# A change to a kernel

A Trainium2 kernel in Tile. Each change is traced through the code before it is run; then its result is given, and at the end why.

## The inputs

From the reference program:

~~~python
D_MODEL = 1024
BATCH = 1
SEQ = 1024
DEPTH = 1
N_MEM = 256
SB_HEADS = 8
SB_HEAD_DIM = 64
SB_WIDTH = SB_HEADS * SB_HEAD_DIM
ML_HEADS = 4
ML_HEAD_DIM = 128
ML_WIDTH = ML_HEADS * ML_HEAD_DIM
ML_CONV = 4
ML_CHUNK = 128
XA_HEADS = 4
XA_HEAD_DIM = 128
XA_WIDTH = XA_HEADS * XA_HEAD_DIM
N_BRANCH = 3
D_FF = 2816
FF_CONV = 3
Q_BLOCK = 128
EPS = 1e-6
IN_SIZES = (SB_WIDTH, SB_WIDTH, SB_WIDTH, ML_WIDTH, ML_WIDTH, ML_WIDTH, ML_WIDTH,
            ML_HEADS, ML_HEADS, XA_WIDTH, N_BRANCH * D_MODEL)
IN_TOTAL = sum(IN_SIZES)
kernel_name = 'stickbreak_mlstm_memxattn_convffn_hybrid'
_drawn_inputs = setup_inputs
def setup_inputs(seed: int = 0) -> dict:
    key = jax.random.key(seed)
    ks = jax.random.split(key, 24)
    def nrm(k, shape, scale):
        return jax.random.normal(k, shape, jnp.float32) * scale
    def gain(k, shape):
        return 1.0 + 0.02 * jax.random.normal(k, shape, jnp.float32)
    return {
        'x': nrm(ks[0], (BATCH, SEQ, D_MODEL), 1.0),
        'mem': nrm(ks[1], (BATCH, N_MEM, D_MODEL), 1.0),
        'g_mix': gain(ks[2], (DEPTH, D_MODEL)),
        'w_in': nrm(ks[3], (DEPTH, D_MODEL, IN_TOTAL), D_MODEL ** -0.5),
        'ml_conv_w': nrm(ks[4], (DEPTH, ML_CONV, 2 * ML_WIDTH), ML_CONV ** -0.5),
        'ml_conv_b': nrm(ks[5], (DEPTH, 2 * ML_WIDTH), 0.01),
        'ml_b_i': nrm(ks[6], (DEPTH, ML_HEADS), 0.1),
        'ml_b_f': jnp.linspace(3.0, 6.0, ML_HEADS, dtype=jnp.float32)[None, :] + nrm(ks[7], (DEPTH, ML_HEADS), 0.1),
        'ml_g_out': gain(ks[8], (DEPTH, ML_HEADS, ML_HEAD_DIM)),
        'g_mem': gain(ks[9], (DEPTH, D_MODEL)),
        'w_mem_kv': nrm(ks[10], (DEPTH, D_MODEL, 2 * XA_WIDTH), D_MODEL ** -0.5),
        'xa_g_q': gain(ks[11], (DEPTH, XA_HEAD_DIM)),
        'xa_g_k': gain(ks[12], (DEPTH, XA_HEAD_DIM)),
        'w_sb_out': nrm(ks[13], (DEPTH, SB_WIDTH, D_MODEL), SB_WIDTH ** -0.5),
        'w_ml_out': nrm(ks[14], (DEPTH, ML_WIDTH, D_MODEL), ML_WIDTH ** -0.5),
        'w_xa_out': nrm(ks[15], (DEPTH, XA_WIDTH, D_MODEL), XA_WIDTH ** -0.5),
        'w_o': nrm(ks[16], (DEPTH, D_MODEL, D_MODEL), D_MODEL ** -0.5),
        'g_ffn': gain(ks[17], (DEPTH, D_MODEL)),
        'w_up': nrm(ks[18], (DEPTH, D_MODEL, 2 * D_FF), D_MODEL ** -0.5),
        'ff_conv_w': nrm(ks[19], (DEPTH, FF_CONV, 2 * D_FF), FF_CONV ** -0.5),
        'ff_conv_b': nrm(ks[20], (DEPTH, 2 * D_FF), 0.01),
        'w_down': nrm(ks[21], (DEPTH, D_FF, D_MODEL), D_FF ** -0.5),
    }
def setup_inputs(seed=0):
    import zlib
    import numpy as np
    out = dict(_drawn_inputs(seed))
    spreads = {}
    factors = {'g_mix': 4.01,
     'ml_conv_b': 64.0,
     'ml_b_i': 200.0,
     'ml_g_out': 96.2,
     'g_mem': 8.0,
     'xa_g_q': 8.0,
     'xa_g_k': 8.0,
     'g_ffn': 13.711,
     'ff_conv_b': 27.327}
    for name, (base, spread) in spreads.items():
        noise = np.random.default_rng([zlib.crc32(name.encode()), seed]).standard_normal(out[name].shape)
        drawn = base * np.exp(spread * noise) if base else spread * noise
        out[name] = __import__('jax').numpy.asarray(drawn.astype(out[name].dtype))
    for name, factor in factors.items():
        out[name] = (out[name] * factor).astype(out[name].dtype)
    return out
~~~

## The kernel

This version passes the check below.

~~~python
import math
from contextlib import ExitStack
import concourse.bass as bass
import concourse.tile as tile
from concourse import mybir
from concourse.masks import make_identity
from concourse._compat import with_exitstack
F32 = mybir.dt.float32
F32R = mybir.dt.float32r
AF = mybir.ActivationFunctionType
ALU = mybir.AluOpType
AX = mybir.AxisListType
PSUM = bass.MemoryType.PSUM
DRAM = bass.MemoryType.DRAM
P = 128
D = 1024
S = 1024
HALF = 512
KT = D // P
NMEM = 256
SBH, SBD = 8, 64
MLH, MLD = 4, 128
XAH, XAD = 4, 128
DFF = 2816
NF = DFF // P
NCH = S // P
EPS = 1e-6
NG = 4
NEG = -1.0
C_GMIX, C_GMEM, C_GFFN, C_CW, C_CB, C_GOUT, C_GQ, C_GK, C_FW, C_FB, C_BI, C_BF, C_END = (
    0, 8, 16, 24, 56, 64, 68, 69, 70, 202, 246, 247, 248)
T_SBQ, T_SBK, T_MLQ, T_MLK, T_MLO, T_XAQ, T_GATE = 0, 4, 8, 12, 16, 20, 24
@with_exitstack
def tile_hybrid_layer(ctx: ExitStack, tc: tile.TileContext, xT, memT, vecs, w_t, w_n, w_kv, w_if,
                      w_br, w_o, w_up, w_dn, outT):
    nc = tc.nc
    const = ctx.enter_context(tc.tile_pool(name="const", bufs=1))
    sb = ctx.enter_context(tc.tile_pool(name="sb", bufs=1))
    mx = ExitStack()
    mlp = mx.enter_context(tc.tile_pool(name="mlp", bufs=1))
    ps = ctx.enter_context(tc.tile_pool(name="ps", bufs=2, space=PSUM))
    dr = ctx.enter_context(tc.tile_pool(name="dr", bufs=1, space=DRAM))
    uid = [0]
    def nm(s):
        uid[0] += 1
        return f"{s}_{uid[0]}"
    BUFS = {"h": 16, "pg": 16, "sf": 8, "raw": 2, "whi": 2, "wlo": 2, "hf": 6, "me": 2,
            "mw": 8, "sm": 22, "px": 2, "x2": 4}
    late = [None]
    def T(shape, tag, dt=F32, bufs=None):
        pool = {"mw": mlp, "mst": mlp, "ga": mlp, "gm": mlp,  "px": late[0]}.get(tag, sb)
        return pool.tile(shape, dt, tag=tag, name=nm(tag), bufs=bufs or BUFS[tag])
    def page(tag="pg", dt=F32):
        return T([P, S], tag, dt)
    def half(dt=F32):
        return T([P, HALF], "hf", dt)
    def sf(n=HALF):
        return T([P, n], "sf")
    def small(n, p=P):
        return T([p, n], "sm")
    def bank(tag):
        return ps.tile([P, HALF], F32, tag=tag, name=nm("ps_" + tag), bufs=2)
    def dtile(shape, name):
        return dr.tile(shape, F32, tag=name, name=name)
    def hs(h):
        return slice(h * HALF, (h + 1) * HALF)
    def ts(t):
        return slice(t * P, (t + 1) * P)
    ident = const.tile([P, P], F32, tag="ident", name="ident")
    make_identity(nc, ident)
    ones = const.tile([P, P], F32, tag="ones", name="ones")
    nc.vector.memset(ones, 1.0)
    ones_r = const.tile([P, 2], F32R, tag="ones_r", name="ones_r")
    nc.vector.tensor_copy(ones_r, ones[:, :2])
    nhalf = const.tile([P, 8], F32, tag="nhalf", name="nhalf")
    nc.vector.memset(nhalf, -0.5)
    vec = const.tile([P, C_END], F32, tag="vec", name="vec")
    def col(i, n=1):
        return vec[:, i:i + n]
    def split(src, hi, lo, eng=None):
        nc.scalar.activation(hi, src, AF.Copy)
        (eng or nc.vector).tensor_sub(lo, src, hi.bitcast(F32))
    def wsplit(src, tag=None, eng=None):
        raw = T([P, S], "raw")
        nc.sync.dma_start(raw, src)
        hi = T([P, S], tag or "whi", F32R)
        lo = T([P, S], tag or "wlo", F32R)
        split(raw, hi, lo, eng)
        return hi, lo
    def mm3(out, lh, ll, rh, rl, start, stop):
        nc.tensor.matmul(out, lh, rh, start=start, stop=False)
        nc.tensor.matmul(out, lh, rl, start=False, stop=False)
        nc.tensor.matmul(out, ll, rh, start=False, stop=stop)
    def rstd_cols(ps_cols, n, width):
        c = small(8)[:, :n]
        nc.vector.tensor_scalar(c, ps_cols, 1.0 / width, EPS, op0=ALU.mult, op1=ALU.add)
        r = small(8)[:, :n]
        nc.gpsimd.tensor_tensor(r, c, nhalf[:, :n], op=ALU.pow)
        return r
    def rstd_rows(acc, n):
        nt = n // P
        pc = bank("tr")
        for t in range(nt):
            nc.tensor.matmul(pc[:, t:t + 1], acc[:, ts(t)], ones[:, :1], start=True, stop=True)
        return spread(rstd_cols(pc[:, :nt], nt, D), nt)
    def spread(r, nt):
        n = nt * P
        dg = half()
        for t in range(nt):
            nc.vector.tensor_scalar(dg[:, ts(t)], ident, r[:, t:t + 1], None, op0=ALU.mult)
        pb = bank("tr")
        nc.tensor.matmul(pb[:, :n], ones, dg[:, :n], start=True, stop=True)
        return pb[:, :n]
    def norm_split(src, g, rows, hi, lo, eng=None):
        n = src.shape[-1]
        t = half()[:, :n]
        nc.vector.scalar_tensor_tensor(t, src, g, rows, op0=ALU.mult, op1=ALU.mult)
        split(t, hi, lo, eng)
    nc.sync.dma_start(vec, vecs)
    mraw = [page() for _ in range(2)]
    mh = [page(dt=F32R) for _ in range(2)]
    ml = [page(dt=F32R) for _ in range(2)]
    for i in range(2):
        nc.sync.dma_start(mraw[i].rearrange("p (k m) -> p k m", k=4),
                          memT[4 * i:4 * i + 4].rearrange("k p m -> p k m"))
        for k in range(4):
            c = slice(k * NMEM, (k + 1) * NMEM)
            g = col(C_GMEM + 4 * i + k)
            nc.scalar.activation(mh[i][:, c], mraw[i][:, c], AF.Copy, scale=g)
            nc.vector.scalar_tensor_tensor(ml[i][:, c], mraw[i][:, c], g, mh[i][:, c].bitcast(F32),
                                           op0=ALU.mult, op1=ALU.subtract)
    gqk = const.tile([P, 1], F32, tag="gqk", name="gqk")
    nc.vector.tensor_mul(gqk, col(C_GQ), col(C_GK))
    xkv_d = dtile([XAH, P, 2, NMEM], "xkv_d")
    def mem_stats():
        for i in range(2):
            nc.scalar.activation(mraw[i], mraw[i], AF.Square)
        a, b = mraw
        nc.vector.tensor_add(a, a, b)
        nc.vector.tensor_add(a[:, :512], a[:, :512], a[:, 512:])
        nc.vector.tensor_add(a[:, :256], a[:, :256], a[:, 256:512])
        pc = bank("tr")
        for t in range(2):
            nc.tensor.matmul(pc[:, t:t + 1], a[:, ts(t)], ones[:, :1], start=True, stop=True)
        return rstd_cols(pc[:, :2], 2, D)
    def mem_mm(which, tag):
        pm = [bank(tag) for _ in range(2)]
        for b in range(4):
            wh, wl = wsplit(w_kv[which, b])
            for m in range(2):
                for kk in range(2):
                    k = 2 * b + kk
                    c = slice((k % 4) * NMEM + m * P, (k % 4) * NMEM + (m + 1) * P)
                    mm3(pm[m], mh[k // 4][:, c], ml[k // 4][:, c], wh[:, hs(kk)], wl[:, hs(kk)],
                        k == 0, k == KT - 1)
        return pm
    def mem_keys(pm, rm):
        for m in range(2):
            ss = small(8)
            kn = half()
            for h in range(XAH):
                nc.scalar.activation(kn[:, ts(h)], pm[m][:, ts(h)], AF.Square, scale=rm[:, m:m + 1],
                                     accum_out=ss[:, h:h + 1])
            r = rstd_cols(ss[:, :XAH], XAH, XAD)
            for h in range(XAH):
                nc.vector.tensor_scalar(kn[:, ts(h)], pm[m][:, ts(h)], rm[:, m:m + 1], r[:, h:h + 1],
                                        op0=ALU.mult, op1=ALU.mult)
            pt = bank("tr")
            for h in range(XAH):
                nc.tensor.transpose(pt[:, ts(h)], kn[:, ts(h)], ident)
            kt = half()
            nc.vector.tensor_scalar(kt, pt, gqk, None, op0=ALU.mult)
            nc.sync.dma_start(xkv_d[:, :, 0, ts(m)].rearrange("h p m -> p h m"), kt.rearrange("p (h m) -> p h m", h=XAH))
    def mem_values(pm, rm):
        for m in range(2):
            v = half()
            nc.scalar.activation(v, pm[m], AF.Copy, scale=rm[:, m:m + 1])
            nc.sync.dma_start(xkv_d[:, :, 1, ts(m)].rearrange("h p v -> p h v"), v.rearrange("p (h v) -> p h v", h=XAH))
    hh = [page("h", F32R) for _ in range(KT)]
    hl = [page("h", F32R) for _ in range(KT)]
    def x_load(h):
        xr = []
        for i in range(4):
            t = page()
            nc.sync.dma_start(t.rearrange("p (k r) -> p k r", k=2),
                              xT[2 * i:2 * i + 2, :, hs(h)].rearrange("k p r -> p k r"))
            xr += [t[:, hs(0)], t[:, hs(1)]]
        return xr
    def x_norm(h, xr):
        a = None
        for k in range(KT):
            sq = sf()
            nc.scalar.activation(sq, xr[k], AF.Square)
            if a is None:
                a = sq
            else:
                nc.vector.tensor_add(a, a, sq)
        rows = rstd_rows(a, HALF)
        for k in range(KT):
            norm_split(xr[k], col(C_GMIX + k), rows, hh[k][:, hs(h)], hl[k][:, hs(h)],
                       nc.gpsimd if k % 2 else None)
    pk = mem_mm(0, "pj")
    xr = {1: x_load(1)}
    rm = mem_stats()
    x_norm(1, xr[1])
    pv = mem_mm(1, "z")
    xr[0] = x_load(0)
    mem_keys(pk, rm)
    x_norm(0, xr[0])
    mem_values(pv, rm)
    def proj(src, rh, rl, consume, halves=(1, 0), tag="pj"):
        wh, wl = wsplit(src)
        for h in halves:
            p = bank(tag() if callable(tag) else tag)
            for k in range(KT):
                mm3(p, wh[:, ts(k)], wl[:, ts(k)], rh[k][:, hs(h)], rl[k][:, hs(h)], k == 0, k == KT - 1)
            consume(h, p)
    def proj_in(i, consume):
        proj(w_t[i], hh, hl, consume)
    def proj_nat(which, consume):
        ws = [wsplit(w_n[which, b], None if b < 2 else "pg") for b in range(4)]
        for t in range(NCH - 1, -1, -1):
            p = bank("pj")
            for k in range(KT):
                wh, wl = ws[k // 2]
                mm3(p, hh[k][:, ts(t)], hl[k][:, ts(t)], wh[:, hs(k % 2)], wl[:, hs(k % 2)],
                    k == 0, k == KT - 1)
            consume(t, p)
    def sb_qk(p):
        qs = [page(dt=F32R) for _ in range(2)]
        ks = [page(dt=F32R) for _ in range(2)]
        kl = page(dt=F32R)
        A, B = slice(0, 64), slice(64, 128)
        def eq(h, b):
            c = hs(h)
            nc.scalar.activation(qs[0][A, c], b[A], AF.Copy)
            nc.scalar.activation(qs[1][B, c], b[B], AF.Copy)
            nc.vector.tensor_sub(qs[0][B, c], b[A], qs[0][A, c].bitcast(F32))
            nc.vector.tensor_sub(qs[1][A, c], b[B], qs[1][B, c].bitcast(F32))
        def ek(h, b):
            c = hs(h)
            nc.scalar.activation(ks[0][A, c], b[A], AF.Copy)
            nc.scalar.activation(ks[1][B, c], b[B], AF.Copy)
            nc.scalar.activation(ks[0][B, c], b[A], AF.Copy)
            nc.scalar.activation(ks[1][A, c], b[B], AF.Copy)
            nc.vector.tensor_sub(kl[A, c], b[A], ks[0][A, c].bitcast(F32))
            nc.vector.tensor_sub(kl[B, c], b[B], ks[1][B, c].bitcast(F32))
        proj_in(T_SBQ + p, eq)
        proj_in(T_SBK + p, ek)
        return qs, ks, kl
    y_d = [dtile([4, P, S], f"y{b}_d") for b in range(3)]
    def store_y(b, j, h, src_ps):
        t = T([P, HALF], "me")
        nc.scalar.activation(t, src_ps, AF.Copy)
        nc.sync.dma_start(y_d[b][j, :, hs(h)], t)
    def sb_attn(p, st):
        qs, ks, kl = st
        pv = None
        for rb in range(NCH - 1, -1, -1):
            nb = NCH - rb
            if rb % 4 == 3:
                pv = bank("pv")
            prev = [None, None]
            for o in range(0, nb, 4):
                m = min(4, nb - o)
                w = m * P
                c = slice((rb + o) * P, (rb + o) * P + w)
                wt = []
                for a in range(2):
                    q = slice(64 * a, 64 * a + 64)
                    g, f = sf(), sf(HALF + 1)
                    z = bank("z")
                    nc.tensor.matmul(z[:, :w], qs[a][:, ts(rb)], ks[a][:, c], start=True, stop=False)
                    nc.tensor.matmul(z[:, :w], qs[a][q, ts(rb)], kl[q, c], start=False, stop=True)
                    nc.scalar.activation(f[:, 1:w + 1], z[:, :w], AF.Sigmoid, scale=-0.125)
                    nc.scalar.activation(g[:, :w], z[:, :w], AF.Sigmoid, scale=0.125)
                    if o == 0:
                        nc.gpsimd.affine_select(out=f[:, 1:P + 1], in_=f[:, 1:P + 1], pattern=[[1, P]],
                                                compare_op=ALU.is_gt, fill=1.0, base=0, channel_multiplier=-1)
                        nc.gpsimd.affine_select(out=g[:, :P], in_=g[:, :P], pattern=[[1, P]],
                                                compare_op=ALU.is_gt, fill=0.0, base=0, channel_multiplier=-1)
                        nc.vector.memset(f[:, 0:1], 1.0)
                        init = 1.0
                    else:
                        nc.vector.tensor_copy(f[:, 0:1], prev[a])
                        init = f[:, 0:1]
                    nc.vector.tensor_tensor_scan(f[:, 1:w + 1], f[:, 1:w + 1], f[:, 1:w + 1], init,
                                                 op0=ALU.mult, op1=ALU.bypass)
                    nc.vector.tensor_mul(g[:, :w], g[:, :w], f[:, 0:w])
                    prev[a] = f[:, w:w + 1]
                    pt = bank("tr")
                    for j in range(m):
                        nc.tensor.transpose(pt[:, ts(j)], g[:, ts(j)], ident)
                    t = T([P, HALF], ("me", "hf")[a])
                    nc.scalar.activation(t[:, :w], pt[:, :w], AF.Copy)
                    wt.append(t)
                for j in range(m):
                    s = rb + o + j
                    for a in range(2):
                        nc.tensor.matmul(
                            pv[64 * a:64 * a + 64, ts(rb % 4)],
                            sbv[s // 2][:, s % 2, (2 * p + a) * 64:(2 * p + a + 1) * 64],
                            wt[a][:, ts(j)], start=(o + j == 0), stop=(o + j == nb - 1))
            if rb % 4 == 0:
                store_y(0, p, rb // 4, pv)
    st = sb_qk(0)
    sbv = [T([P, 2, HALF], "pg") for _ in range(4)]
    def ev_sbv(t, p):
        nc.scalar.activation(sbv[t // 2][:, t % 2, :], p, AF.Copy)
    proj_nat(0, ev_sbv)
    wraw = T([P, KT, 8], "hf")
    nc.sync.dma_start(wraw, w_if.rearrange("p (k n) -> p k n", n=8))
    wif = T([P, KT, P], "pg", F32R)
    nc.vector.memset(wif.bitcast(F32), 0.0)
    for g in range(2):
        src = wraw[:, :, 4 * g:4 * g + 4]
        hi = wif[:, :, 32 * g:32 * g + 4]
        nc.scalar.activation(hi, src, AF.Copy)
        nc.vector.tensor_sub(wif[:, :, 64 + 32 * g:68 + 32 * g], src, hi.bitcast(F32))
    if_d = dtile([2, MLH, S], "if_d")
    for h in (1, 0):
        p = bank("pj")
        for k in range(KT):
            nc.tensor.matmul(p[:100], wif[:, k, :100], hh[k][:, hs(h)], start=(k == 0), stop=False)
            nc.tensor.matmul(p[:100], wif[:, k, :100], hl[k][:, hs(h)], start=False, stop=(k == KT - 1))
        for g in range(2):
            a, b = half(), half()
            nc.scalar.activation(a[:MLH], p[64 + 32 * g:68 + 32 * g], AF.Copy)
            nc.vector.scalar_tensor_tensor(b[:MLH], p[32 * g:32 * g + 4], vec[:MLH, C_BI + g:C_BI + g + 1],
                                           a[:MLH], op0=ALU.add, op1=ALU.add)
            nc.sync.dma_start(if_d[g, :, hs(h)], b[:MLH])
    R = NCH * MLH
    def rows_tile():
        return T([R, P], "mw")
    gi, gf = rows_tile(), rows_tile()
    for g, t in ((0, gi), (1, gf)):
        nc.sync.dma_start(t, if_d[g].rearrange("h (c t) -> c h t", t=P))
    e = rows_tile()
    nc.scalar.activation(e, gf, AF.Abs)
    nc.scalar.activation(e, e, AF.Exp, scale=-1.0)
    u = rows_tile()
    nc.vector.tensor_scalar(u, e, 1.0, None, op0=ALU.add)
    lu = rows_tile()
    nc.scalar.activation(lu, u, AF.Ln)
    nc.vector.scalar_tensor_tensor(e, u, 1.0, e, op0=ALU.subtract, op1=ALU.subtract)
    nc.vector.reciprocal(u, u)
    nc.vector.tensor_mul(e, e, u)
    nc.vector.tensor_sub(lu, lu, e)
    bcur = rows_tile()
    nc.vector.scalar_tensor_tensor(bcur, gf, 0.0, lu, op0=ALU.min, op1=ALU.subtract)
    def suffix(cur, op):
        s = 1
        while s < P:
            nxt = rows_tile()
            nc.vector.tensor_tensor(nxt[:, :P - s], cur[:, :P - s], cur[:, s:], op=op)
            nc.vector.tensor_copy(nxt[:, P - s:], cur[:, P - s:])
            cur = nxt
            s *= 2
        return cur
    bcum = suffix(bcur, ALU.add)
    ga = T([R, P], "ga", bufs=1)
    nc.vector.tensor_sub(ga, gi, bcum)
    amax = suffix(ga, ALU.max)
    bl_d = dtile([2, R], "bl_d")
    nc.sync.dma_start(bl_d[0].rearrange("(r o) -> r o", o=1), bcum[:, 0:1])
    nc.sync.dma_start(bl_d[1].rearrange("(r o) -> r o", o=1), amax[:, 0:1])
    last = small(16, MLH)
    for g in range(2):
        nc.sync.dma_start(last[:, 8 * g:8 * g + 8].rearrange("h (c o) -> h c o", o=1),
                          bl_d[g].rearrange("(c h o) -> h c o", h=MLH, o=1))
    mp = small(8, MLH)
    nc.vector.memset(mp, 0.0)
    for c in range(NCH - 1, 0, -1):
        nc.vector.tensor_scalar(mp[:, c - 1:c], mp[:, c:c + 1], last[:, 8 + c:9 + c], last[:, c:c + 1],
                                op0=ALU.max, op1=ALU.add)
    mp_d = dtile([NCH, MLH], "mp_d")
    nc.sync.dma_start(mp_d.rearrange("c (h o) -> h c o", o=1), mp.rearrange("h (c o) -> h c o", o=1))
    mprev = small(1, R)
    nc.sync.dma_start(mprev, mp_d.rearrange("c (h o) -> (c h) o", o=1))
    gm = T([R, P], "gm", bufs=1)
    nc.vector.tensor_scalar(gm, amax, mprev, -1.0, op0=ALU.max, op1=ALU.mult)
    ge = rows_tile()
    nc.scalar.activation(ge, gm, AF.Exp, bias=mprev)
    gw = rows_tile()
    nc.scalar.activation(gw, ga, AF.Exp, bias=gm[:, 0:1])
    gfl = rows_tile()
    nc.vector.tensor_sub(gfl, gm, bcum)
    nc.scalar.activation(gfl, gfl, AF.Exp)
    me_d = dtile([2, R, P], "me_d")
    nc.sync.dma_start(me_d[0], gm)
    nc.sync.dma_start(me_d[1], ge)
    pt = bank("tr")
    for i, t in enumerate((ga, gw, gfl)):
        nc.tensor.transpose(pt[:, i * R:(i + 1) * R], t, ident[:R, :R])
    cols = const.tile([P, 3, R], F32, tag="cols", name="cols")
    nc.vector.tensor_copy(cols.rearrange("p a r -> p (a r)"), pt[:, :3 * R])
    for p in range(4):
        sb_attn(p, st)
        if p < 3:
            st = sb_qk(p + 1)
    v_d = dtile([NCH, P, HALF], "v_d")
    def ev_v(t, p):
        v = half()
        nc.scalar.activation(v, p, AF.Copy)
        nc.sync.dma_start(v_d[t], v)
    proj_nat(1, ev_v)
    gate_d = dtile([3 * KT, P, S], "gate_d")
    def gate_out(i, h, src, dst):
        nc.scalar.activation(dst, src, AF.Tanh, scale=0.5)
        nc.sync.dma_start(gate_d[i, :, hs(h)], dst)
    for i in range(NG):
        proj_in(T_GATE + i, lambda h, p, i=i: gate_out(i, h, p, half()))
    cyc = [0, 0]
    BANKS = ["pj", "z", "tr", "pv"]
    def any_bank():
        cyc[1] += 1
        return bank(BANKS[cyc[1] % len(BANKS)])
    def pair(tag):
        t = T([P, 2, HALF], tag, F32R)
        return t[:, 0], t[:, 1]
    def quarter(tag):
        return [pair(tag) for _ in range(4)]
    def qring(src):
        cyc[0] += 1
        t = pair(("whi", "wlo")[cyc[0] % 2])
        split(src, *t)
        return t
    def prod(a, b):
        p = any_bank()
        for k in range(4):
            mm3(p, a[0][:, ts(k)], a[1][:, ts(k)], *b[k], k == 0, k == 3)
        return p
    def pool_op(out, x, y, op):
        nc.gpsimd.tensor_tensor(out, x, y, op=op)
    def seven(tag, w1, w2, x, consume, early=False):
        raw = []
        for w in (w1, w2):
            if tag == "x2":
                raw += [T([P, HALF], tag) for _ in range(2)]
                for i in range(2):
                    nc.sync.dma_start(raw[i - 2], w[:, hs(i)])
            else:
                r = T([P, S], tag)
                nc.sync.dma_start(r, w)
                raw += [r[:, hs(0)], r[:, hs(1)]]
        a1, b1, a2, b2 = raw
        p1 = prod(qring(a1), x["au"])
        e1, c11 = sf()[:, :HALF], sf()[:, :HALF]
        nc.scalar.activation(e1, p1, AF.Copy)
        p2 = prod(qring(b1), x["bu"])
        nc.vector.tensor_add(c11, e1, p2)
        if early:
            s1, s2 = half(), half()
        else:
            sA = T([P, 2, HALF], "pg")
            s1, s2 = sA[:, 0], sA[:, 1]
        pool_op(s1, a2, b2, ALU.add)
        pool_op(s2, s1, a1, ALU.subtract)
        yield
        p5 = prod(qring(s1), x["t1"])
        p6 = prod(qring(s2), x["t2"])
        consume(0, 1, c11)
        u4, c22 = sf()[:, :HALF], sf()[:, :HALF]
        nc.vector.tensor_add(e1, e1, p6)
        nc.vector.tensor_add(u4, e1, p5)
        yield
        sB = T([P, 2, HALF], "pg")
        s3, s4 = sB[:, 0], sB[:, 1]
        pool_op(s3, a1, a2, ALU.subtract)
        p7 = prod(qring(s3), x["t3"])
        nc.vector.tensor_add(e1, e1, p7)
        nc.vector.tensor_add(c22, u4, p7)
        pool_op(s4, b1, s2, ALU.subtract)
        p3 = prod(qring(s4), x["bl"])
        nc.vector.tensor_add(u4, u4, p3)
        consume(0, 0, u4)
        p4 = prod(qring(b2), x["t4"])
        nc.vector.tensor_add(e1, e1, p4)
        consume(1, 1, e1)
        consume(1, 0, c22)
        yield
    RAWS = ["raw", "pg"]
    def halves_of(k0, h):
        return [(hh[k][:, hs(h)], hl[k][:, hs(h)]) for k in range(k0, k0 + 4)]
    gx = {"au": halves_of(0, 1), "bu": halves_of(4, 1), "bl": halves_of(4, 0), "t3": halves_of(0, 0)}
    for n in ("t1", "t2", "t4"):
        gx[n] = quarter("pg")
    def f32(ap):
        return ap.bitcast(F32)
    for k in range(4):
        au, bu, bl, al = (gx[n][k] for n in ("au", "bu", "bl", "t3"))
        t, w = sf()[:, :HALF], sf()[:, :HALF]
        nc.vector.tensor_sub(t, f32(al[0]), f32(au[0]))
        pool_op(w, f32(al[1]), f32(au[1]), ALU.subtract)
        nc.vector.tensor_add(t, t, w)
        split(t, *gx["t1"][k])
        nc.vector.tensor_sub(t, f32(bl[0]), t)
        nc.vector.tensor_add(t, t, f32(bl[1]))
        split(t, *gx["t2"][k])
        nc.vector.tensor_sub(w, f32(bu[0]), t)
        nc.vector.tensor_add(w, w, f32(bu[1]))
        split(w, *gx["t4"][k])
        nc.vector.tensor_sub(t, t, f32(au[0]))
        nc.vector.tensor_sub(t, t, f32(au[1]))
        split(t, *al)
    un = [0]
    def unit(i, j, consume):
        for _ in seven(RAWS[un[0] % 2], w_t[i], w_t[j], gx, consume):
            pass
        un[0] += 1
    gn = [NG]
    def gate_unit():
        i = gn[0]
        gn[0] += 2
        unit(T_GATE + i, T_GATE + i + 1, lambda j, h, c: gate_out(i + j, h, c, c))
    KAP = (0.5, 0.5 / math.sqrt(MLD))
    cw = const.tile([P, 40], F32, tag="cw", name="cw")
    for g in range(2):
        for a, b, n in ((0, C_CW, 16), (32, C_CB, 4)):
            nc.vector.tensor_scalar(cw[:, a + g * n:a + (g + 1) * n], col(b + g * n, n), KAP[g], None,
                                    op0=ALU.mult)
    def conv(h, p, taps, bias, out, halo):
        n = len(taps)
        nc.scalar.activation(out, p, AF.Identity, bias=bias, scale=taps[0])
        for s in range(1, n):
            nc.vector.scalar_tensor_tensor(out[:, :HALF - s], p[:, s:], taps[s], out[:, :HALF - s],
                                           op0=ALU.mult, op1=ALU.add)
        if h == 1:
            nc.vector.tensor_copy(halo[:, :n - 1], p[:, :n - 1])
        else:
            for s in range(1, n):
                nc.vector.scalar_tensor_tensor(out[:, HALF - s:], halo[:, :s], taps[s], out[:, HALF - s:],
                                               op0=ALU.mult, op1=ALU.add)
    qk_d = dtile([2 * MLH, P, S], "qk_d")
    o_d = dtile([MLH, P, S], "o_d")
    def ml_qk(i):
        halo = [small(4), small(4)]
        def ev(g, h, p):
            j = 4 * g + i
            taps = [cw[:, 4 * j + 3 - s:4 * j + 4 - s] for s in range(4)]
            y, th = half(), half()
            conv(h, p, taps, cw[:, 32 + j:33 + j], y, halo[g])
            nc.scalar.activation(th, y, AF.Tanh, scale=0.5 / KAP[g])
            nc.vector.scalar_tensor_tensor(y, th, 1.0, y, op0=ALU.add, op1=ALU.mult)
            nc.sync.dma_start(qk_d[j, :, hs(h)], y)
        unit(T_MLQ + i, T_MLK + i, ev)
    def ml_o(j):
        def ev(g, h, p):
            nc.scalar.activation(p, p, AF.Tanh, scale=0.5)
            nc.vector.tensor_scalar(p, p, 1.0, 0.5, op0=ALU.add, op1=ALU.mult)
            nc.sync.dma_start(o_d[j + g, :, hs(h)], p)
        unit(T_MLO + j, T_MLO + j + 1, ev)
    def ml_chunk(g, c, state):
        hd = (2 * g, 2 * g + 1)
        qk = T([P, 2, 2, P], "x2")
        for i in range(2):
            nc.sync.dma_start(qk[:, i], qk_d[4 * i + 2 * g:4 * i + 2 * g + 2, :, ts(c)].rearrange("h p t -> p h t"))
        q, k = qk[:, 0], qk[:, 1]
        vx = T([P, 2, 129], "hf")
        nc.gpsimd.memset(vx[:, :, 128:129], 1.0)
        nc.sync.dma_start(vx[:, :, :P], v_d[c, :, 256 * g:256 * g + 256].rearrange("p (h v) -> p h v", h=2))
        og = T([P, 2, P], "mw")
        nc.sync.dma_start(og, o_d[2 * g:2 * g + 2, :, ts(c)].rearrange("h p t -> p h t"))
        me = T([P, 2, 2, P], "me")
        for i in range(2):
            nc.sync.dma_start(me[:, i].rearrange("p h t -> p (h t)"),
                              me_d[i, 4 * c + 2 * g:4 * c + 2 * g + 2].rearrange("h t -> (h t)")
                              .partition_broadcast(P))
        nc.gpsimd.affine_select(out=me[:, 0], in_=me[:, 0], pattern=[[0, 2], [-1, P]], compare_op=ALU.is_ge,
                                fill=-1e30, base=0, channel_multiplier=1)
        dt_ = T([P, 2, P], "mw")
        qt = T([P, 2, P], "mw")
        for i, h in enumerate(hd):
            r = 4 * c + h
            nc.scalar.activation(dt_[:, i], me[:, 0, i], AF.Exp, bias=cols[:, 0, r:r + 1])
            nc.gpsimd.tensor_mul(qt[:, i], q[:, i], me[:, 1, i])
        pz = bank("z")
        for i in range(2):
            nc.tensor.matmul(pz[:, ts(i)], k[:, i], q[:, i], start=True, stop=True)
        nc.vector.tensor_mul(dt_.rearrange("p h t -> p (h t)"), dt_.rearrange("p h t -> p (h t)"), pz[:, :2 * P])
        pn = bank("pv")
        first = state[0] is None
        for i, h in enumerate(hd):
            o_ = pn[:, i * 129:(i + 1) * 129]
            if not first:
                nc.tensor.matmul(o_, qt[:, i], state[0][:, i], start=True, stop=False)
            nc.tensor.matmul(o_, dt_[:, i], vx[:, i], start=first, stop=True)
        if c > 0:
            kw = T([P, 2, P], "mw")
            pk = bank("tr")
            for i, h in enumerate(hd):
                nc.tensor.transpose(pk[:, ts(i)], k[:, i], ident)
            for i, h in enumerate(hd):
                r = 4 * c + h
                nc.vector.tensor_scalar(kw[:, i], pk[:, ts(i)], cols[:, 1, r:r + 1], None, op0=ALU.mult)
            pst = bank("z")
            for i, h in enumerate(hd):
                nc.tensor.matmul(pst[:, i * 129:(i + 1) * 129], kw[:, i], vx[:, i], start=True, stop=True)
            new = T([P, 2, 129], "mst", bufs=2) if first else state[0]
            for i in range(2):
                s_ = pst[:, i * 129:(i + 1) * 129]
                if first:
                    nc.vector.tensor_copy(new[:, i], s_)
                else:
                    nc.vector.scalar_tensor_tensor(new[:, i], new[:, i], me[:, 1, i, 0:1], s_,
                                                   op0=ALU.mult, op1=ALU.add)
            state[0] = new
        pn2 = pn[:, :258].rearrange("p (h v) -> p h v", h=2)
        rd = small(2)
        r0 = 4 * c + 2 * g
        nc.vector.scalar_tensor_tensor(rd, pn2[:, :, 128], -1.0, cols[:, 2, r0:r0 + 2],
                                       op0=ALU.mult, op1=ALU.max)
        nc.vector.tensor_tensor(rd, rd, pn2[:, :, 128], op=ALU.max)
        nc.vector.reciprocal(rd, rd)
        ss = small(2)
        yn = T([P, 2, P], "mw")
        for i in range(2):
            nc.scalar.activation(yn[:, i], pn2[:, i, :P], AF.Square, scale=rd[:, i:i + 1],
                                 accum_out=ss[:, i:i + 1])
        rr = rstd_cols(ss, 2, MLD)
        for i in range(2):
            nc.vector.tensor_scalar(yn[:, i], pn2[:, i, :P], rd[:, i:i + 1], rr[:, i:i + 1],
                                    op0=ALU.mult, op1=ALU.mult)
        py = bank("tr")
        for i in range(2):
            nc.tensor.transpose(py[:, ts(i)], yn[:, i], ident)
        for i, h in enumerate(hd):
            nc.vector.scalar_tensor_tensor(og[:, i], py[:, ts(i)], col(C_GOUT + h), og[:, i], op0=ALU.mult, op1=ALU.mult)
        nc.sync.dma_start(y_d[1][2 * g:2 * g + 2, :, ts(c)].rearrange("h p t -> p h t"), og)
    for i in range(4):
        ml_qk(i)
        gate_unit()
    for i in (0, 2):
        ml_o(i)
    state = [[None], [None]]
    for c in range(NCH - 1, -1, -1):
        for g in range(2):
            ml_chunk(g, c, state[g])
    xq_d = dtile([XAH, P, S], "xq_d")
    def xa_q(h0):
        def ev(g, h, p):
            sq = half()
            nc.scalar.activation(sq, p, AF.Square)
            pc = bank("tr")
            nc.tensor.matmul(pc, ones, sq, start=True, stop=True)
            nc.vector.tensor_scalar(sq, pc, 1.0 / XAD, EPS, op0=ALU.mult, op1=ALU.add)
            nc.gpsimd.tensor_tensor(sq, sq, nhalf[:, :1].to_broadcast([P, HALF]), op=ALU.pow)
            nc.vector.scalar_tensor_tensor(p, p, 1.0 / math.sqrt(XAD), sq, op0=ALU.mult, op1=ALU.mult)
            nc.sync.dma_start(xq_d[h0 + g, :, hs(h)], p)
        unit(T_XAQ + h0, T_XAQ + h0 + 1, ev)
    def xa_attn(h):
        kv = T([P, 2, NMEM], "x2")
        nc.sync.dma_start(kv, xkv_d[h])
        for hf in (1, 0):
            q = half()
            nc.sync.dma_start(q, xq_d[h, :, hs(hf)])
            pts = [bank("tr") for _ in range(2)]
            for t2 in range(2):
                z = bank("z")
                for i in range(2):
                    nc.tensor.matmul(z[:, i * NMEM:(i + 1) * NMEM], q[:, ts(2 * t2 + i)], kv[:, 0],
                                     start=True, stop=True)
                mx, sm = small(2), small(2)
                nc.vector.reduce_max(mx, z.rearrange("p (t m) -> p t m", t=2), axis=AX.X)
                nc.vector.tensor_scalar(mx, mx, -1.0, None, op0=ALU.mult)
                pr = sf()
                for i in range(2):
                    c = slice(i * NMEM, (i + 1) * NMEM)
                    nc.scalar.activation(pr[:, c], z[:, c], AF.Exp, bias=mx[:, i:i + 1], accum_out=sm[:, i:i + 1])
                nc.vector.reciprocal(sm, sm)
                for i in range(2):
                    c = slice(i * NMEM, (i + 1) * NMEM)
                    nc.vector.tensor_scalar(pr[:, c], pr[:, c], sm[:, i:i + 1], None, op0=ALU.mult)
                for i in range(2):
                    for m in range(2):
                        nc.tensor.transpose(pts[m][:, ts(2 * t2 + i)],
                                            pr[:, i * NMEM + m * P:i * NMEM + (m + 1) * P], ident)
            pv = bank("pv")
            for m in range(2):
                pT = sf()
                nc.scalar.activation(pT, pts[m], AF.Copy)
                nc.tensor.matmul(pv, kv[:, 1, ts(m)], pT, start=(m == 0), stop=(m == 1))
            store_y(2, h, hf, pv)
    for h in (0, 2):
        xa_q(h)
    for h in range(XAH):
        xa_attn(h)
    for _ in range((3 * KT - gn[0]) // 2):
        gate_unit()
    mx.close()
    late[0] = ctx.enter_context(tc.tile_pool(name="late", bufs=1))
    merged = [page() for _ in range(KT)]
    def get_gate(i):
        th = {}
        for h in (1, 0):
            th[h] = half()
            nc.sync.dma_start(th[h], gate_d[i, :, hs(h)])
        return th
    ths = {i: get_gate(i) for i in range(2)}
    ys = None
    for i in range(3 * KT):
        b, n = i // KT, i % KT
        if n == 0:
            ys = [wsplit(y_d[b][j], "h" if b else "pg") for j in range(4)]
        if n % 2 == 0:
            wh, wl = wsplit(w_br[b, n // 2])
        th = ths.pop(i)
        for h in (1, 0):
            p = bank("pj")
            for j in range(4):
                c = slice(((n % 2) * 4 + j) * P, ((n % 2) * 4 + j + 1) * P)
                mm3(p, wh[:, c], wl[:, c], ys[j][0][:, hs(h)], ys[j][1][:, hs(h)], j == 0, j == 3)
            dst = merged[n][:, hs(h)]
            if b == 0:
                nc.vector.scalar_tensor_tensor(dst, th[h], 1.0, p, op0=ALU.add, op1=ALU.mult)
            else:
                nc.vector.scalar_tensor_tensor(th[h], th[h], 1.0, p, op0=ALU.add, op1=ALU.mult)
                nc.vector.tensor_add(dst, dst, th[h])
        if i + 2 < 3 * KT:
            ths[i + 2] = get_gate(i + 2)
    m_hi = [page("pg", F32R) for _ in range(KT)]
    m_lo = [page("h", F32R) for _ in range(KT)]
    for h in (1, 0):
        for n in range(KT):
            split(merged[n][:, hs(h)], m_hi[n][:, hs(h)], m_lo[n][:, hs(h)])
    x1_d = dtile([KT, P, S], "x1_d")
    full = {1: [page() for _ in range(4)]}
    def fullk(h, k):
        return full[h][k // 2][:, hs(k % 2)]
    def h2_full(h, rows, x1s, k):
        nc.vector.scalar_tensor_tensor(fullk(h, k), x1s[k], col(C_GFFN + k), rows, op0=ALU.mult, op1=ALU.mult)
    def h2_upper(rows, x1s, k):
        h2_full(1, rows, x1s, k)
        split(fullk(1, k), *(bau, bbu)[k // 4][k % 4])
    bau, bbu = quarter("pg"), quarter("h")
    for h in (1, 0):
        x1s = []
        acc = half()
        def ev(d):
            def f(h, p):
                xr = half()
                nc.sync.dma_start(xr, xT[d, :, hs(h)])
                x1 = T([P, HALF], "x2") if h == 0 and d < 4 else sf()[:, :HALF]
                nc.vector.scalar_tensor_tensor(x1, p, 0.5, xr, op0=ALU.mult, op1=ALU.add)
                nc.sync.dma_start(x1_d[d, :, hs(h)], x1)
                x1s.append(x1)
                if d == 0:
                    nc.scalar.activation(acc, x1, AF.Square)
                else:
                    nc.scalar.activation(xr, x1, AF.Square)
                    nc.vector.tensor_add(acc, acc, xr)
            return f
        for d in range(KT):
            proj(w_o[d], m_hi, m_lo, ev(d), halves=(h,))
            if h == 0 and d > 0:
                if d == 1:
                    rows = rstd_rows(kept[0], HALF)
                for k in range(KT * (d - 1) // 7, KT * d // 7):
                    h2_upper(rows, kept[1], k)
        kept = (acc, x1s)
    act_d = dtile([NF, P, S], "act_d")
    RAWS[1:] = ("px", "x2")
    def ffn_up(f):
        ys = {}
        halo = [small(4), small(4)]
        def ev(g, h, p):
            i = g * NF + f
            taps = [col(C_FW + 3 * i + 2 - s) for s in range(3)]
            y = half() if g == 0 else T([P, HALF], "me")
            conv(h, p, taps, col(C_FB + i), y, halo[g])
            if g == 0:
                ys[h] = y
            else:
                nc.scalar.activation(y, y, AF.Silu)
                pool_op(ys[h], y, ys[h], ALU.mult)
                nc.sync.dma_start(act_d[f, :, hs(h)], ys[h])
        return seven(RAWS[f % 3], w_up[f], w_up[NF + f], fx, ev, f < 2)
    fx = {}
    NE = 3
    rows = rstd_rows(kept[0], HALF)
    up = [ffn_up(f) for f in range(NF)]
    full[0] = [page("h") for _ in range(4)]
    t1, t2 = quarter("h"), quarter("h")
    bbl, t3 = quarter("pg"), quarter("pg")
    fx.update(au=bau, bu=bbu, bl=bbl, t1=t1, t2=t2, t3=t3)
    for u in up[:NE]:
        next(u)
    for k in range(4):
        h2_full(0, rows, kept[1], k)
        nc.vector.tensor_sub(fullk(1, k), fullk(0, k), fullk(1, k))
        split(fullk(1, k), *t1[k])
    for k in range(4):
        h2_full(0, rows, kept[1], 4 + k)
        nc.vector.tensor_sub(fullk(1, k), fullk(0, 4 + k), fullk(1, k))
        split(fullk(1, k), *t2[k])
    next(up[0])
    for k in range(4):
        nc.vector.tensor_sub(fullk(1, 4 + k), fullk(1, 4 + k), fullk(1, k))
    next(up[1])
    for k in range(4):
        nc.vector.tensor_sub(fullk(0, k), fullk(0, 4 + k), fullk(0, k))
        split(fullk(0, k), *t3[k])
    for k in range(4):
        split(fullk(0, 4 + k), *bbl[k])
    next(up[2])
    t4 = fx["t4"] = quarter("h")
    for k in range(4):
        split(fullk(1, 4 + k), *t4[k])
    for i, u in enumerate(up):
        for _ in u:
            pass
    held = {}
    def act_pair(f2):
        if f2 not in held:
            out = []
            for f in (2 * f2, 2 * f2 + 1):
                raw = T([P, S], "px")
                nc.sync.dma_start(raw, act_d[f])
                tag = "h" if f < 8 else "pg"
                hi, lo = page(tag, F32R), page(tag, F32R)
                split(raw, hi, lo)
                out.append((hi, lo))
            if f2 < 7 or f2 == 10:
                held[f2] = out
            return out
        return held[f2]
    for dh in range(2):
        pb = [bank(t) for _ in range(2) for t in ("pj", "z", "tr", "pv")]
        order = list(range(11)) if dh == 0 else [10, 0, 7, 1, 8, 2, 9, 3, 4, 5, 6]
        def down(f2, wt, ac, d, h):
            for ff in range(2):
                c = slice(ff * HALF + d * P, ff * HALF + (d + 1) * P)
                mm3(pb[2 * d + h], wt[0][:, c], wt[1][:, c], ac[ff][0][:, hs(h)], ac[ff][1][:, hs(h)],
                    f2 == order[0] and ff == 0, f2 == order[-1] and ff == 1)
        for i in range(0, len(order) - 2):
            f2 = order[i]
            wt, ac = wsplit(w_dn[dh, f2]), act_pair(f2)
            for d in range(4):
                for h in range(2):
                    down(f2, wt, ac, d, h)
        end = [(f2, wsplit(w_dn[dh, f2]), act_pair(f2)) for f2 in order[-2:]]
        for d in range(4):
            for h in range(2):
                for f2, wt, ac in end:
                    down(f2, wt, ac, d, h)
                dd = 4 * dh + d
                t = half()
                nc.sync.dma_start(t, x1_d[dd, :, hs(h)])
                nc.vector.tensor_add(t, t, pb[2 * d + h])
                nc.sync.dma_start(outT[dd, :, hs(h)], t)
def _lay_out(inp):
    import numpy as np
    f = {k: np.asarray(v) for k, v in inp.items()}
    def tiles(w):
        n = w.shape[1] // P
        return w.reshape(KT, P, n, P).transpose(2, 1, 0, 3).reshape(n, P, KT * P)
    def wide(w):
        return w.reshape(4, 2, P, HALF).transpose(0, 2, 1, 3).reshape(4, P, 2 * HALF)
    def cols(v):
        return v.reshape(-1, P).T
    a = {}
    a["xT"] = f["x"][0][::-1].T.reshape(KT, P, S)
    a["memT"] = f["mem"][0].T.reshape(KT, P, NMEM)
    w = f["w_in"][0]
    o = [0]
    for n in (512, 512, 512, 512, 512, 512, 512, 4, 4, 512, 3072):
        o.append(o[-1] + n)
    sbq, sbk, sbv, mlq, mlk, mlv, mlo, mli, mlf, xaq, gate = (w[:, o[i]:o[i + 1]] for i in range(11))
    a["w_t"] = np.concatenate([tiles(t) for t in (sbq, sbk, mlq, mlk, mlo, xaq, gate)])
    a["w_n"] = np.stack([wide(sbv), wide(mlv)])
    kv = f["w_mem_kv"][0]
    a["w_kv"] = np.stack([wide(kv[:, :512]), wide(kv[:, 512:])])
    a["w_if"] = np.concatenate([mli, mlf], axis=1).reshape(KT, P, 8).transpose(1, 0, 2).reshape(P, KT * 8)
    a["w_br"] = np.stack([
        f[n][0].reshape(4, P, 4, 2, P).transpose(2, 1, 3, 0, 4).reshape(4, P, S)
        for n in ("w_sb_out", "w_ml_out", "w_xa_out")])
    a["w_o"] = tiles(f["w_o"][0])
    a["w_up"] = tiles(f["w_up"][0])
    a["w_dn"] = f["w_down"][0].reshape(NF // 2, 2, P, 2, HALF).transpose(3, 0, 2, 1, 4).reshape(2, NF // 2, P, S)
    z = np.zeros((P, C_END), np.float32)
    z[:, C_GMIX:C_GMIX + 8] = cols(f["g_mix"][0])
    z[:, C_GMEM:C_GMEM + 8] = cols(f["g_mem"][0])
    z[:, C_GFFN:C_GFFN + 8] = cols(f["g_ffn"][0])
    z[:, C_CW:C_CW + 32] = f["ml_conv_w"][0].T.reshape(8, P, 4).transpose(1, 0, 2).reshape(P, 32)
    z[:, C_CB:C_CB + 8] = cols(f["ml_conv_b"][0])
    z[:, C_GOUT:C_GOUT + 4] = f["ml_g_out"][0].T
    z[:, C_GQ] = f["xa_g_q"][0]
    z[:, C_GK] = f["xa_g_k"][0]
    z[:, C_FW:C_FW + 132] = f["ff_conv_w"][0].T.reshape(44, P, 3).transpose(1, 0, 2).reshape(P, 132)
    z[:, C_FB:C_FB + 44] = cols(f["ff_conv_b"][0])
    z[:MLH, C_BI] = f["ml_b_i"][0]
    z[:MLH, C_BF] = f["ml_b_f"][0]
    a["vecs"] = z
    return {k: np.ascontiguousarray(v) for k, v in a.items()}
_ARGS = ("xT", "memT", "vecs", "w_t", "w_n", "w_kv", "w_if", "w_br", "w_o", "w_up", "w_dn")
def kernel(**inputs):
    import numpy as np
    import concourse.bacc as bacc
    from concourse.bass_utils import run_bass_kernel_spmd
    nc = bacc.Bacc("TRN2", target_bir_lowering=False, num_devices=1)
    laid = _lay_out(inputs)
    arrays, args = {}, []
    for name in _ARGS:
        v = laid[name]
        arrays[f"in_{name}_dram"] = v
        args.append(nc.dram_tensor(f"in_{name}_dram", v.shape, mybir.dt.from_np(v.dtype), kind="ExternalInput").ap())
    args.append(nc.dram_tensor("out_0_dram", (KT, P, S), F32, kind="ExternalOutput").ap())
    with tile.TileContext(nc) as tc:
        tile_hybrid_layer(tc, *args)
    r = run_bass_kernel_spmd(nc, [arrays], core_ids=[0])
    o = r.results[0]["out_0_dram"].reshape(D, S)
    return np.ascontiguousarray(o.T[::-1])[None]
~~~

## The check

Each version is built for the chip and then run in the instruction-level simulator with its race detector on. The run must end, and the outputs must be finite and agree with the reference within bounds. A version can fail by a data race, a semaphore race, a deadlock, NaN or inf, wrong values, a read of memory that it has not written, or a refusal by the build. The simulator fills memory that was never written with NaN and refuses most reads of bytes that still belong to an earlier tile. Tile gives a tile its slot at its first write; tiles of one tag take their slots in the order in which the code first writes them, while other ready work may be reordered; a deadlock over slots is found when the kernel is built. The race detector takes semaphore waits and drains, with what follows from them, as order. Queue order serves between TensorE's matmuls and transposes, except in the row-tile case below; on another engine it does not order a compute instruction's write after an earlier compute instruction's read, whatever the distance. It also counts as data races, when nothing orders them, two engines on one PSUM bank and 32-partition quadrant, reads included; two matmuls from different row tiles of one tiling mode into one bank and quadrant; and two Pool instructions in which different Q7 cores both read or both write the same 16 partitions, the cores being counted from each operand's start partition. A wait on an engine's compute instruction covers its earlier compute instructions. Most reads of SBUF or PSUM bytes last written under another tensor's name are refused, padding included.

## Change 1, to the kernel above

~~~diff
--- before.py
+++ after.py
@@ -637,18 +637,20 @@
         for g in range(2):
             ml_chunk(g, c, state[g])
     xq_d = dtile([XAH, P, S], "xq_d")
+    ss_d = dtile([XAH, S], "ss_d")
     def xa_q(h0):
         def ev(g, h, p):
             sq = half()
             nc.scalar.activation(sq, p, AF.Square)
             pc = bank("tr")
-            nc.tensor.matmul(pc, ones, sq, start=True, stop=True)
-            nc.vector.tensor_scalar(sq, pc, 1.0 / XAD, EPS, op0=ALU.mult, op1=ALU.add)
-            nc.gpsimd.tensor_tensor(sq, sq, nhalf[:, :1].to_broadcast([P, HALF]), op=ALU.pow)
-            nc.vector.scalar_tensor_tensor(p, p, 1.0 / math.sqrt(XAD), sq, op0=ALU.mult, op1=ALU.mult)
-            nc.sync.dma_start(xq_d[h0 + g, :, hs(h)], p)
+            nc.tensor.matmul(pc[:1], ones[:, :1], sq, start=True, stop=True)
+            nc.scalar.activation(sq[:1], pc[:1], AF.Copy)
+            nc.sync.dma_start(ss_d[h0 + g:h0 + g + 1, hs(h)], sq[:1])
         unit(T_XAQ + h0, T_XAQ + h0 + 1, ev)
     def xa_attn(h):
+        ss, rs = small(8), small(8)
+        nc.sync.dma_start(ss, ss_d[h].rearrange("(t p) -> p t", p=P))
+        nc.vector.tensor_scalar(rs, rstd_cols(ss, 8, XAD), 1.0 / math.sqrt(XAD), None, op0=ALU.mult)
         kv = T([P, 2, NMEM], "x2")
         nc.sync.dma_start(kv, xkv_d[h])
         for hf in (1, 0):
@@ -657,16 +659,18 @@
             pts = [bank("tr") for _ in range(2)]
             for t2 in range(2):
                 z = bank("z")
+                t0 = 4 * hf + 2 * t2
                 for i in range(2):
                     nc.tensor.matmul(z[:, i * NMEM:(i + 1) * NMEM], q[:, ts(2 * t2 + i)], kv[:, 0],
                                      start=True, stop=True)
                 mx, sm = small(2), small(2)
                 nc.vector.reduce_max(mx, z.rearrange("p (t m) -> p t m", t=2), axis=AX.X)
-                nc.vector.tensor_scalar(mx, mx, -1.0, None, op0=ALU.mult)
+                nc.vector.scalar_tensor_tensor(mx, mx, -1.0, rs[:, t0:t0 + 2], op0=ALU.mult, op1=ALU.mult)
                 pr = sf()
                 for i in range(2):
                     c = slice(i * NMEM, (i + 1) * NMEM)
-                    nc.scalar.activation(pr[:, c], z[:, c], AF.Exp, bias=mx[:, i:i + 1], accum_out=sm[:, i:i + 1])
+                    nc.scalar.activation(pr[:, c], z[:, c], AF.Exp, bias=mx[:, i:i + 1],
+                                         scale=rs[:, t0 + i:t0 + i + 1], accum_out=sm[:, i:i + 1])
                 nc.vector.reciprocal(sm, sm)
                 for i in range(2):
                     c = slice(i * NMEM, (i + 1) * NMEM)
~~~

### Trace

1. The diff, hunk by hunk.
- Hunk 1a: a new DRAM tile `ss_d = dtile([XAH, S], "ss_d")`, shape [4, 1024].
- Hunk 1b, in `xa_q.ev`: the matmul shrinks to `pc[:1]` with `ones[:, :1]` (bank tag "tr"); a ScalarE copy moves `pc[:1]` into `sq[:1]` (tag "hf"); a DMA stores that row to `ss_d`. Removed: the VectorE `tensor_scalar`, the Pool `pow`, the VectorE scaling of `p`, and the DMA `xq_d[h0 + g, :, hs(h)] <- p`.
- Hunk 1c, in `xa_attn`: two new "sm" tiles `ss`, `rs` of [128, 8], a load from `ss_d[h]`, a call of `rstd_cols` (two more "sm" tiles) and a multiply by 1/sqrt(128).
- Hunk 2: `t0 = 4 * hf + 2 * t2`; `mx` is now multiplied by -1 and by `rs[:, t0:t0 + 2]`; the Exp gains `scale=rs[:, t0 + i:t0 + i + 1]`.

2. Who writes `ss_d` before its first read? `xa_q(0)` and `xa_q(2)` each call `unit`, and `seven` calls `consume(0, 1, c11)`, `consume(0, 0, u4)`, `consume(1, 1, e1)`, `consume(1, 0, c22)`. With h0 = 0 the stores are `ss_d[0:1, 512:1024]`, `ss_d[0:1, 0:512]`, `ss_d[1:2, 512:1024]`, `ss_d[1:2, 0:512]`. With h0 = 2 the same four land in rows 2 and 3. Eight stores of 512 floats make 4096 = 4 × 1024 elements. The loop `for h in (0, 2): xa_q(h)` is traced before `xa_attn(0)`, so every row has its writers ahead of the load; `ss_d` is a pool tile, and Tile makes the load wait for those stores.

3. Are the new operands in `ev` legal? `ones[:, :1]` is [128, 1] fp32 in SBUF, `sq` is [128, 512] fp32, and the output `pc[:1]` is [1, 512] fp32: 2048 bytes, one bank, starting at partition 0. It contracts over the 128 partitions, which hold the head dimension, giving the sum of q² for each of 512 tokens. `start=True` overwrites the addressed row, and the copy reads `pc[:1]` only, so partitions 1 to 127 of the bank are never read. The Trainium skill, "PSUM — Partial Sum Buffer", allows ScalarE to read PSUM and forbids it to DMA; here the DMA source is `sq[:1]` in SBUF, so the route is legal.

4. Neighbours on ScalarE. `activation(sq, p, AF.Square)` writes `sq`, the matmul reads it, and `activation(sq[:1], pc[:1], AF.Copy)` overwrites row 0. Can the copy land before the matmul has read row 0? The copy reads `pc[:1]`, the matmul's own output, so its wait on that matmul covers the read of `sq`. The matmul in turn waited on the Square, which orders the two ScalarE writes. The bank "tr" is touched by TensorE and then ScalarE, in that dependent order.

5. What goes with the removed block? The old `scalar_tensor_tensor(p, p, ...)` wrote in place into `c11`, `u4`, `e1`, `c22`. In `seven`, `c11` is not used after its consume; `u4` is read by `tensor_add(c22, u4, p7)` before its consume; `e1` and `c22` are consumed last. No later line depended on the scaled value in SBUF. The "sf" tiles are now released after the Square instead of after a DMA, which is earlier and cannot add a slot cycle. One thing remains from that block: the store into `xq_d`.

6. Who writes `xq_d` now? The name occurs in the kernel at three places: `xq_d = dtile([XAH, P, S], "xq_d")`, the store `nc.sync.dma_start(xq_d[h0 + g, :, hs(h)], p)`, and the load `nc.sync.dma_start(q, xq_d[h, :, hs(hf)])` in `xa_attn`. The diff marks the store with a minus. The three plus lines that take its place are the matmul, the copy and the store to `ss_d`; the next context line is `unit(T_XAQ + h0, T_XAQ + h0 + 1, ev)`, so no store of `p` survives in `ev`. The load stands between the two hunks and is kept: hunk 1 ends at `for hf in (1, 0):`, hunk 2 resumes at `pts = [bank("tr") ...]`, and the two lines between are `q = half()` and the load. The new scheme needs the raw q in `xq_d`, because the matmul still takes `q[:, ts(2 * t2 + i)]`. On the first trip, h = 0 and hf = 1, the DMA reads `xq_d[0, :, 512:1024]`, 128 × 512 × 4 = 262144 bytes with no writer anywhere in the program. The same holds for the middle trip h = 2, hf = 0 and the last trip h = 3, hf = 0. `xq_d` has a tag of its own, and its first write never comes. The fault is a read of never-written DRAM, on every schedule.

7. What follows from that read? Memory never written holds NaN in the simulator. If the read is let through, `q` is NaN, `z` is NaN, and it spreads through `mx`, `pr`, `pv`, `y_d[2]`, `merged`, `x1` and every element of `outT`. The cause in either case is the unwritten read, which comes before any NaN arithmetic. How the builder treats a tile that is read and never written is not in the printed lines, and the Trainium skill does not say.

8. The load of `ss`. `ss_d[h].rearrange("(t p) -> p t", p=P)` puts token 128·t + p at partition p, column t. Each element is its own 4-byte run: 1024 descriptors over 16 engines, 64 each, far below the 65,535 per engine of the Trainium skill, "DMA: Bandwidth & Descriptors". The pattern has a last dimension of step 128 and no trailing unit dimension; whether the builder accepts that form unasked is not shown, so it stays an open, lesser risk of refusal.

9. Indices of `rs`. For hf = 1, t2 = 0: t0 = 4, i = 0 uses q columns 0..127 of the upper half, tokens 512..639, which is column 4. For hf = 1, t2 = 1, i = 1: column 7, tokens 896..1023. For hf = 0, t2 = 1: columns 2 and 3. All lie within 8 columns and match. Since `rs` > 0, exp(rs·z − rs·max z) is the softmax of the scaled logits, so the arithmetic would be right with raw q present.

10. Slots of "sm". Each `xa_attn` takes `ss`, `c`, `r`, `rs` and 4 × 2 tiles `mx`, `sm`: 12 tiles against 22 slots, and `rs` outlives only 8 later ones. Widths stay within the existing `small(16, MLH)`, so no growth. `rstd_cols` with n = 8 reads `nhalf[:, :8]`, the full tile; the Pool `pow` has all operands in SBUF from partition 0. `mx` and `rs` both start at partition 0, meeting the quadrant rule for two SBUF inputs.

11. Weighing. The new tiles, banks, indices and slot counts close at steps 2 to 5, 9 and 10. The certain fault is step 6: `xq_d` lost its only writer and is still loaded at h = 0, hf = 1. A refusal at build, over the unwritten tile or the strided load, is possible but rests on nothing printed; a report as NaN would be the consequence of the same read. The forecast is failure by a read of memory never written.

Verdict before the run: it reads memory that it has not written, or goes out of bounds (chance of passing: 2 in 100).

### Result

The version produced NaN or inf.

~~~text
NonfiniteError: xq_d_6662 has 65536 nan elements, 100%
~~~

## Trying a fix

Step 6 found this fault: `xq_d` lost its only store while `xa_attn` still loads it. The message's 65536 NaN elements at 100% are one load `xq_d[h, :, hs(hf)]`, 128 × 512, wholly unwritten. The raw `p` must be stored again in `ev`.

~~~diff
--- before.py
+++ after.py
@@ -647,4 +647,5 @@
             nc.scalar.activation(sq[:1], pc[:1], AF.Copy)
             nc.sync.dma_start(ss_d[h0 + g:h0 + g + 1, hs(h)], sq[:1])
+            nc.sync.dma_start(xq_d[h0 + g, :, hs(h)], p)
         unit(T_XAQ + h0, T_XAQ + h0 + 1, ev)
     def xa_attn(h):
~~~

Eight stores, four heads times two halves, now cover all of `xq_d` before the loads, and `seven` does not write a consumed tile afterwards, so raw q is stored. The "sf" tiles again live until a DMA, as in the passing kernel. The run reached the simulator, so the strided `ss` load was built. What remains is a hidden fault in the `rs` scaling or the one-row sum, whose indices recount correctly. Chance of passing: 92 in 100.

The patched version passed the check.

The run confirms the restored store and, together with it, the one-row sum, the `ss_d` load and the `rs` scaling; no run tested those alone, and the patched version was not run on a chip. The patch cures the fault and adds no needless order. It gives up only the removal of that store, which raw q needs; the store could also stand before the Square, since `ev` never writes `p`.

## Why change 1 failed

The deciding rule is in the kernel's data flow and the check: the bytes that a load takes from a DRAM tile need a writer before that load, since the simulator fills unwritten memory with NaN. Before the change the closing store of `ev` protected the load in `xa_attn`, and Tile made that load wait for it.

A chip would be harmed too (not run): the code never delivers q to the attention matmul, so the logits would come from whatever that DRAM held.

The trace in hindsight. Step 6 decided it, by listing the three uses of `xq_d`. Step 11 and the verdict named the right fault but expected a report of a read of memory never written; the version failed by NaN.

The results settle two doubts. Step 7 left open how the builder treats a tile that is read and never written: here, for the DRAM tile `xq_d`, it built the kernel, and the simulator reported the tile itself, before the spread to `outT` that step 7 sketched. Step 8 left open the strided load of `ss_d`: the patched version keeps it and passes. The pass also agrees with the indices and the scaling of step 9 and the slot count of step 10, which hold.

To carry over. When a change deletes lines that store into a DRAM tile, as here where a normalisation moved from the producer to the consumer, list every DRAM tile stored in those lines and check that each later load of it still has writers before it that cover the loaded range.
